# A change to a kernel

A Trainium2 kernel in raw Bass. Each change is traced through the code before it is run; then its result is given, and at the end why.

## The inputs

From the reference program:

~~~python
D_MODEL = 1024
BATCH = 1
SEQ = 512
DEPTH = 2
N_MIXERS = 2
EPS = 1e-6
SSM_EXPAND = 2
SSM_D_INNER = SSM_EXPAND * D_MODEL
SSM_HEAD_DIM = 64
SSM_HEADS = SSM_D_INNER // SSM_HEAD_DIM
SSM_GROUPS = 8
SSM_HEADS_PER_GROUP = SSM_HEADS // SSM_GROUPS
SSM_STATE = 128
SSM_CONV = 4
SSM_CHUNK = 128
SSM_BC_DIM = SSM_GROUPS * SSM_STATE
SSM_CONV_DIM = SSM_D_INNER + 2 * SSM_BC_DIM
SSM_IN_DIM = SSM_D_INNER + SSM_CONV_DIM + SSM_HEADS
ATT_HEAD_DIM = 64
ATT_Q_HEADS = D_MODEL // ATT_HEAD_DIM
ATT_KV_HEADS = 4
ATT_GQA = ATT_Q_HEADS // ATT_KV_HEADS
ATT_WIDTH = ATT_Q_HEADS * ATT_HEAD_DIM
ATT_KV_WIDTH = ATT_KV_HEADS * ATT_HEAD_DIM
ATT_IN_DIM = 2 * ATT_WIDTH + 2 * ATT_KV_WIDTH
WINDOW = 128
ATT_BLOCK = 128
ROPE_THETA = 500000.0
ROPE_DIM = ATT_HEAD_DIM // 4
N_SSM_LAYERS = (DEPTH + 1) // 2
N_ATT_LAYERS = DEPTH // 2
DEPTH_2 = 1
GDN_HEADS = 4
GDN_HEAD_DIM = 128
MLSTM_HEADS = 4
MLSTM_HEAD_DIM = 128
GDN_W = GDN_HEADS * GDN_HEAD_DIM
CONV_WIDTH = 4
GDN_CHUNK = 64
def setup_inputs(seed=0):
    out = dict(first_inputs(seed))
    for name, value in second_inputs(seed + 1).items():
        if name != "x":
            out[name + "_2"] = value
    return out
def setup_inputs(seed=0):
    import zlib
    import numpy as np
    out = dict(_drawn_inputs(seed))
    spreads = {}
    factors = {'att_sinks': 7.412,
     'norm_mix_w_2': 8.0,
     'gdn_norm_w_2': 22.122,
     'mlstm_i_bias_2': 41.374,
     'mlstm_norm_w_2': 64.0,
     'norm_xa_w_2': 22.646,
     'norm_mem_w_2': 22.414,
     'norm_ffn_w_2': 64.0,
     'peer_u_2': 2.676,
     'norm_final_w_2': 32.342}
    for name, (base, spread) in spreads.items():
        noise = np.random.default_rng([zlib.crc32(name.encode()), seed]).standard_normal(out[name].shape)
        drawn = base * np.exp(spread * noise) if base else spread * noise
        out[name] = __import__('jax').numpy.asarray(drawn.astype(out[name].dtype))
    for name, factor in factors.items():
        out[name] = (out[name] * factor).astype(out[name].dtype)
    return out
~~~

## The kernel

This version passes the check below. Parts that the changes do not touch are left out, as marked.

~~~python
from contextlib import ExitStack
import concourse.bass as bass
from concourse import mybir
F32 = mybir.dt.float32
F32R = mybir.dt.float32r
U32 = mybir.dt.uint32
I32 = mybir.dt.int32
ALU = mybir.AluOpType
ACT = mybir.ActivationFunctionType
AX = mybir.AxisListType
P = 128
SEQ = 512
TT = SEQ // P
D = 1024
DT = D // P
EPS = 1e-6
RING = 4
UNIT = 1024
H_AT, PARTS_AT = 122, 154
DI = 2048
HEADS, HD = 32, 64
# ... lines 22 to 24 left out
XS_T, BC_T = DI // P, GROUPS * STATE // P
CM_T = XS_T + 2 * BC_T
QH, KVH, AD = 16, 4, 64
QW, KVW = QH * AD, KVH * AD
# ... lines 29 to 32 left out
GH, GD = 4, 128
MH, MD = 4, 128
MEM = 256
# ... lines 36 to 39 left out
    def __init__(self, eng, sem, start=0):
        self.eng, self.sem, self.n, self.turn = eng, sem, start, None
# ... lines 42 to 51 left out
        self.turn, self.n = (i, per, self.n), 0
    def end_loop(self, count):
        _, per, base = self.turn
        assert self.n == per
        self.turn, self.n = None, base + count * per
class Machine:
    def __init__(self, nc, ctx, ins, out):
        self.nc, self.ins, self.out = nc, ins, out
        self.spent = []
        self.steps_at = {}
        self.unit = 0
        self.streamed = 0
        self.banks = [ctx.enter_context(nc.psum_tensor(f"bank{i}", [P, 512], F32)) for i in range(8)]
# ... lines 65 to 68 left out
        self.w_split = ctx.enter_context(nc.semaphore("w_split"))
        self.w_held = ctx.enter_context(nc.semaphore("w_held"))
        self.w_used = ctx.enter_context(nc.semaphore("w_used"))
        self.split = 0
        self.parts = None
        self.dve_step = ctx.enter_context(nc.semaphore("dve_step"))
# ... lines 75 to 77 left out
        self.ident = sb("ident", [P, P])
# ... lines 79 to 81 left out
        self.after = sb("after", [P, P])
# ... lines 83 to 86 left out
        self.kept = nc.dram_tensor("xa_kept", [2, P, MT * D], F32, kind="Internal").ap()
    def sem(self, scope, name):
        handle = self.nc.alloc_semaphore(name)
        scope.callback(self.spent.append, handle)
        return handle
    def clear_signals(self):
        self.nc.clear_and_free_semaphores(self.spent)
        self.nc.all_engine_barrier()
        self.spent = []
    def open_parts(self, scope):
        self.parts = scope.enter_context(self.nc.sbuf_tensor(f"w_parts_{self.unit}", [P, 2, 2, UNIT], F32R))
    def at(self, kb, name, shape, dtype=F32):
        return self.nc.alloc_sbuf_tensor_at(name, shape, dtype, offset=self.floor + int(kb * 1024))
    def place_parts(self):
        self.parts = self.at(PARTS_AT, f"w_parts_{self.unit}", [P, 2, 2, UNIT], F32R)
    def steps(self, eng, sem):
        return Steps(eng, sem, self.steps_at.get(id(sem), 0))
    def keep(self, steps):
        self.steps_at[id(steps.sem)] = steps.n
# ... lines 106 to 110 left out
    def col(self, name, i=0, n=1):
        at = self.ins["col_at"][name] + i
        return self.cols[:, at:at + n]
def stream_weights(m, sp, n):
# ... lines 115 to 130 left out
def split_weights(m, pool, n):
# ... lines 132 to 134 left out
    def four(i, first, fresh):
        for s in range(RING):
# ... lines 137 to 141 left out
            high, low = (m.parts[:, s % 2, x, :] for x in range(2))
# ... lines 143 to 151 left out
def split_ahead(m, pool, n, parts=None, pause=None):
    for u in range(m.split, m.split + n):
        high, low = ((m.parts if parts is None else parts)[:, u % 2, x, :] for x in range(2))
# ... lines 155 to 161 left out
        pool.tensor_tensor(low, m.ring[:, u % RING, :], high, ALU.subtract).then_inc(m.w_split, 1)
    m.split += n
PASSES = ((0, 0), (0, 1), (1, 0))
def columns_out(m, pe, n, rhs, width, free, free0, banks):
    u0 = m.unit
    m.unit += n
    with pe.Fori(0, n // RING) as i:
        for s in range(RING):
            pe.wait_ge(m.w_split, i * RING + (u0 + s + 1))
            pe.wait_ge(free, i * RING + (free0 + s))
            mm = column(m, pe, s, rhs, banks[s][:, 0:width])
            mm.then_inc(m.w_used, 1)
def column(m, pe, s, rhs, out, ready=None):
    for k in range(DT):
        if ready is not None:
            pe.wait_ge(ready, k + 1)
        for a, b in PASSES:
            mm = pe.matmul(out, m.parts[:, s % 2, a, k * P:(k + 1) * P], rhs[b][:, k, :],
                           start=(k == 0 and (a, b) == PASSES[0]), stop=(k == DT - 1 and (a, b) == PASSES[-1]))
# ... lines 181 to 187 stand in the diff
            m.unit += 1
            pe.wait_ge(m.w_split, u + 1)
            if ready is not None and c == 0:
                pe.wait_ge(ready, 2 * kk + 2)
# ... lines 192 to 197 stand in the diff
                                       m.parts[:, u % 2, b, (k % 2) * 512:(k % 2 + 1) * 512],
                                       start=(k == 0 and (a, b) == PASSES[0]),
                                       stop=(k == kt - 1 and (a, b) == PASSES[-1]), skip_group_check=True)
                if kk == kt // 2 - 1:
                    if t < tiles - 1:
                        mm.then_inc(done, 1)
            mm.then_inc(m.w_used, 1)
            after(c, kk)
def wait_tokens(m, eng, u0, kt, tiles, done, c, t):
    if t < tiles - 1:
        eng.wait_ge(done, (tiles - 1) * c + t + 1)
    else:
        eng.wait_ge(m.w_used, u0 + (c + 1) * kt // 2)
class NormTurn:
    def __init__(self, m, c, name, src, turned, gain, tiles, width, banks, kb, kb_diag):
        self.m, self.src, self.turned = m, src, turned
        self.gain, self.tiles, self.width, self.banks = gain, tiles, width, banks
# ... lines 215 to 217 left out
        sem = lambda n: m.sem(c, f"{name}_{n}")
        self.sums_ready, self.mean_ready, self.rstd_ready, self.diag_ready = sem("sums"), sem("mean"), sem("rstd"), sem("diag")
        self.turned_in_bank, self.high_ready, self.turned_ready = sem("bank"), sem("high"), sem("turned")
# ... lines 221 to 240 left out
    def tensor(self, pe, ks):
        pe.wait_ge(self.diag_ready, self.tiles)
        for k in ks:
            if k >= len(self.banks):
                pe.wait_ge(self.turned_ready, k - len(self.banks) + 1)
            for t in range(self.tiles):
                mm = pe.matmul(self.banks[k % len(self.banks)][:, t * P:(t + 1) * P], self.src[:, t, k * P:(k + 1) * P],
                               self.diag[:, t, :], start=True, stop=True)
            mm.then_inc(self.turned_in_bank, 1)
    def scalar_turned(self, act):
        for k in range(self.width // P):
            act.wait_ge(self.turned_in_bank, k + 1)
            act.activation(self.turned[0][:, k, :], self.banks[k % len(self.banks)][:, 0:self.tiles * P], ACT.Copy,
                           scale=self.gain(k)).then_inc(self.high_ready, 1)
    def vector_turned(self, dve):
        for k in range(self.width // P):
            dve.wait_ge(self.high_ready, k + 1)
            dve.scalar_tensor_tensor(self.turned[1][:, k, :], self.banks[k % len(self.banks)][:, 0:self.tiles * P], self.gain(k),
                                     self.turned[0][:, k, :], ALU.mult, ALU.subtract).then_inc(self.turned_ready, 1)
# ... lines 260 to 264 left out
        self.squared, self.mean_ready, self.ready = (m.sem(c, name + x) for x in ("_squared", "_mean", "_ready"))
# ... lines 266 to 280 left out
    def scalar(self, act):
        act.wait_ge(self.mean_ready, 1)
        act.activation(self.stat[:, 0, :], self.stat[:, 2, :], ACT.Sqrt).then_inc(self.ready, 1)
        act.wait_ge(self.ready, 1)
class RowOf:
    def __init__(self, m, c, name, kb, rms, bank):
        self.m, self.rms, self.bank = m, rms, bank
        self.diag = m.at(kb, name + "_diag", [P, TT, P])
        self.row = m.at(kb + 2, name + "_row", [P, SEQ])
        self.diag_ready, self.done = m.sem(c, name + "_diag"), m.sem(c, name + "_done")
# ... lines 291 to 294 left out
    def tensor(self, pe):
        pe.wait_ge(self.diag_ready, TT)
        for t in range(TT):
            mm = pe.matmul(self.bank[:, t * P:(t + 1) * P], self.m.ones[:, :], self.diag[:, t, :], start=True, stop=True)
        mm.then_inc(self.done, 1)
# ... lines 300 to 302 left out
class Turn:
    def __init__(self, m, c, name, src, h, gain, bank):
        self.m, self.src, self.h, self.gain, self.bank = m, src, h, gain, bank
        self.in_bank, self.high_ready, self.ready = (m.sem(c, name + x) for x in ("_in_bank", "_high", "_ready"))
    def tensor(self, pe, k, t):
        mm = pe.transpose(self.bank(k)[:, t * P:(t + 1) * P], self.src[:, t, k * P:(k + 1) * P], self.m.ident[:, :])
        if t == TT - 1:
            mm.then_inc(self.in_bank, 1)
    def scalar(self, act, k):
        act.wait_ge(self.in_bank, k + 1)
        act.activation(self.h[0][:, k, :], self.bank(k)[:, :], ACT.Copy, scale=self.gain(k)).then_inc(self.high_ready, 1)
    def vector(self, dve, k):
        dve.wait_ge(self.high_ready, k + 1)
        dve.scalar_tensor_tensor(self.h[1][:, k, :], self.bank(k)[:, :], self.gain(k), self.h[0][:, k, :],
                                 ALU.mult, ALU.subtract).then_inc(self.ready, 1)
LOWER, UPPER = 0, 4
GATED_AHEAD = 4
AHEAD = 2
class Out:
    def __init__(self, m, c, name, kt, lhs, lhs_ready, h, gain):
        self.m, self.kt, self.lhs, self.lhs_ready = m, kt, lhs, lhs_ready
        self.out_done, self.added = m.sem(c, name + "_out_done"), m.sem(c, name + "_added")
        self.u0 = m.unit
        self.turn = Turn(m, c, name + "_turn", m.resid, h, gain, self.turn_bank)
    def bank_of(self, ch, t):
        return self.m.banks[(UPPER, LOWER)[ch] + t]
    def wait(self, eng, ch, t):
        wait_tokens(self.m, eng, self.u0, self.kt, TT, self.out_done, ch, t)
class PlainOut(Out):
# ... lines 332 to 340 stand in the diff
                pe.wait_ge(self.added, TT)
# ... lines 342 to 348 stand in the diff
                if t == 0:
                    pe.wait_ge(self.turn.ready, k - 3)
                self.turn.tensor(pe, k, t)
    def vector(self, dve, step):
        for ch in range(2):
            for t in range(TT):
                self.wait(dve, ch, t)
                here = self.m.resid[:, t, ch * 512:(ch + 1) * 512]
                dve.tensor_tensor(here, here, self.bank_of(ch, t)[:, :], ALU.add).then_inc(self.added, 1)
# ... lines 358 to 376 left out
    def __init__(self, m, c, name, kt, lhs, lhs_ready, h, gain, rms, y, junk, kb, post, extra=None):
        super().__init__(m, c, name, kt, lhs, lhs_ready, h, gain)
        self.rms, self.y, self.junk, self.extra = rms, y, junk, extra
# ... lines 380 to 384 left out
        self.gain_loaded, self.squared, self.weighed, self.half_mean, self.root_ready = (
            m.sem(c, name + x) for x in ("_gain_loaded", "_squared", "_weighed", "_half_mean", "_root"))
# ... lines 387 to 390 left out
    def tensor(self, pe, before_bank=nothing, beside=nothing):
        tokens_out(self.m, pe, 2, self.kt, self.lhs, TT, self.out_done, before_bank, self.bank_of, self.lhs_ready, beside)
        for t in range(TT):
            pe.wait_ge(self.added, t + 1)
            for k in range(DT):
                if t == 0 and k >= 4:
                    pe.wait_ge(self.weighed, TT + k - 3)
                self.turn.tensor(pe, k, t)
# ... lines 399 to 454 left out
        block = c.enter_context(nc.Block())
        @block.sync
        def _(sp):
            load_tokens(m, sp, 0)
            sp.dma_start(m.cols[:, :], m.ins["cols"]).then_inc(m.cols_loaded, 16)
# ... lines 460 to 484 left out
        buffers = mamba_out_attention_in(m, z_gate, mem_h)
# ... lines 486 to 522 left out
        self.m, self.width, self.banks = m, width, banks
        self.w = m.at(kb, name + "_w", [P, DT, width])
        self.parts = m.at(kb + 1, name + "_w_parts", [P, 2, DT, width], F32R)
        self.narrow = m.at(kb + 3, name + "_narrow", [P, SEQ])
        self.loaded, self.split, self.done, self.copied = (m.sem(c, f"{name}_{n}") for n in
                                                           ("loaded", "split", "done", "copied"))
    def tensor(self, pe, h):
        wide, turned = self.banks
# ... lines 531 to 541 left out
    def scalar(self, act, dst, rms):
        act.wait_ge(self.done, 1)
        act.activation(self.narrow[0:self.width, :], self.banks[0][0:self.width, :], ACT.Copy).then_inc(self.copied, 1)
        act.wait_ge(self.done, 2)
        for t in range(TT):
            act.activation(dst[:, t, :], self.banks[1][:, t * self.width:(t + 1) * self.width], ACT.Copy, scale=rms.of(t))
def mamba_in(m, z_gate, conved, dt_raw, rows):
    nc, ins = m.nc, m.ins
    ZC = DI // 512
    with ExitStack() as c:
        sem = lambda n: m.sem(c, n)
# ... lines 553 to 556 left out
        rms = RootMean(m, c, "ssm_norm", 110, 1)
        row = RowOf(m, c, "ssm_rstd", 111, rms, m.banks[LOWER + 3])
        turn = Turn(m, c, "ssm_turn", m.resid, h, lambda k: m.col("pre_norm0", k), lambda k: m.banks[UPPER + k % 4])
# ... lines 560 to 564 left out
        block = c.enter_context(nc.Block())
# ... lines 566 to 578 left out
        def _(pool):
            split_weights(m, pool, 4 * ZC + CM_T)
            split_small(pool, raw.w, raw.parts, raw.loaded, raw.split)
# ... lines 582 to 590 left out
            def before_bank(ch, t):
                if ch == 1 and t == 0:
                    pe.wait_ge(turn.ready, DT)
                if ch >= 2:
                    pe.wait_ge(z_read, 4 * (ch - 2) + t + 1)
# ... lines 596 to 604 left out
        def _(dve):
            step = m.steps(dve, m.dve_step)
            for k in range(DT):
                turn.vector(dve, k)
            rms.vector(dve, step)
            row.vector_diag(dve)
            row.vector(dve, step)
            convolve(m, dve, step, CM_T, u1, "ssm_conv_w", "ssm_conv_b", row.row[:, :], acc, silu_done, conv_done)
            m.keep(step)
# ... lines 614 to 932 left out
    nc, ins = m.nc, m.ins
    qk, v, gate = (m.at(33, "att_qk", [P, TT, QW + KVW]), m.at(53, "att_v", [P, TT, KVW]), m.at(57, "att_gate", [P, TT, QW]))
    with ExitStack() as c:
        turned = [m.at(33 + 32 * x, f"ssm_y_{y}", [P, XS_T, SEQ], F32R) for x, y in enumerate(("high", "low"))]
# ... lines 937 to 939 left out
        kt = XS_T
# ... lines 941 to 943 left out
        rms = RootMean(m, c, "att_norm", 97.25, 1)
# ... lines 945 to 950 left out
        block = c.enter_context(nc.Block())
        @block.sync
        def _(sp):
            out.sync(sp)
            stream_weights(m, sp, kt)
            project.sync(sp)
        @block.gpsimd
        def _(pool):
            split_weights(m, pool, kt)
            split_ahead(m, pool, RING, pause=(out.added, TT))
            split_weights(m, pool, project.units - RING)
# ... lines 962 to 969 left out
            def beside(ch, kk):
                if ch == 0 and kk < kt // 2 - TURNED_FIRST // 2:
                    turn_gated(range(2 * kk + TURNED_FIRST, 2 * kk + TURNED_FIRST + 2))
# ... lines 973 to 1006 left out
    def __init__(self, m, c, name, src, turned, tiles, width, banks, gain=None):
        self.gain = gain
        self.m, self.src, self.turned, self.tiles, self.width, self.banks = m, src, turned, tiles, width, banks
        self.turned_in_bank = m.sem(c, name + "_bank")
        self.high_ready = m.sem(c, name + "_high")
        self.turned_ready = m.sem(c, name + "_turned")
# ... lines 1013 to 1018 left out
    def tensor(self, pe, ks):
        for k in ks:
            if k >= len(self.banks):
                pe.wait_ge(self.turned_ready, k - len(self.banks) + 1)
            for t in range(self.tiles):
                mm = pe.transpose(self.banks[k % len(self.banks)][:, t * P:(t + 1) * P], self.src[:, t, k * P:(k + 1) * P],
                                  self.m.ident[:, :])
            mm.then_inc(self.turned_in_bank, 1)
    def scalar_turned(self, act):
        for k in range(self.width // P):
            act.wait_ge(self.turned_in_bank, k + 1)
            act.activation(self.turned[0][:, k, :], self.banks[k % len(self.banks)][:, 0:self.tiles * P], ACT.Copy,
                           scale=self.gain(k) if self.gain else 1.0)\
               .then_inc(self.high_ready, 1)
    def vector_turned(self, dve):
        for k in range(self.width // P):
            dve.wait_ge(self.high_ready, k + 1)
            bank = self.banks[k % len(self.banks)][:, 0:self.tiles * P]
            if self.gain:
                dve.scalar_tensor_tensor(self.turned[1][:, k, :], bank, self.gain(k), self.turned[0][:, k, :],
                                         ALU.mult, ALU.subtract).then_inc(self.turned_ready, 1)
            else:
                dve.tensor_tensor(self.turned[1][:, k, :], bank, self.turned[0][:, k, :], ALU.subtract)\
                   .then_inc(self.turned_ready, 1)
def attention(m, qk, v, gate, mem_h):
    nc = m.nc
    turned = m.at(73, "att_turned", [P, (QW + KVW) // P, SEQ])
# ... lines 1046 to 1050 left out
        sem = lambda n: m.sem(c, n)
        self.m, self.qk, self.v, self.gate, self.h, self.h_ready, self.rms, self.u0 = m, qk, v, gate, h, h_ready, rms, u0
# ... lines 1053 to 1058 left out
        self.done, self.read, self.pos_loaded, self.sin_ready, self.ang_ready = (
            sem("att_in_done"), sem("att_in_read"), sem("att_pos_loaded"), sem("att_sin_ready"), sem("att_ang_ready"))
    def bank_of(self, ch, t):
        return self.m.banks[(UPPER, LOWER)[ch % 2] + t]
# ... lines 1063 to 1066 left out
        def before_bank(ch, t):
            if ch == 0:
                pe.wait_ge(self.h_ready, max(2, t + 1))
            if ch >= 2:
                pe.wait_ge(self.read, TT * (ch - 2) + t + 1)
# ... lines 1072 to 1077 left out
        qk, v, gate = self.qk, self.v, self.gate
        act.wait_ge(self.ang_ready, 1)
        act.activation(self.ang[:, 3:5, :, :], self.ang[:, 1:3, :, :], ACT.Sin).then_inc(self.sin_ready, 1)
        for ch in range(self.CH):
# ... lines 1082 to 1109 left out
        c2 = round((2 * math.pi - c1) * 2.0 ** 19) / 2.0 ** 19
# ... lines 1111 to 1131 left out
def attention_core(m, qk, v, gate, turned, mem_h):
# ... lines 1133 to 1135 left out
    with ExitStack() as c:
        sem = lambda n: m.sem(c, n)
# ... lines 1138 to 1163 left out
        block = c.enter_context(nc.Block())
        @block.sync
        def _(sp):
            sp.dma_start(sinks[:, :], m.row("att_sinks", QH)).then_inc(sink_loaded, 16)
            stream_weights(m, sp, N)
            sp.wait_ge(side_copied, copies_before(max(turn_after)) + 2)
            sp.dma_start(m.kept[0], mem_v[:, :, :].rearrange("p t d -> p (t d)")).then_inc(side_stored, 16)
            sp.wait_ge(side_copied, N + len(turn_after))
            sp.dma_start(m.kept[1], mem_k[:, :, :].rearrange("p k n -> p (k n)")).then_inc(side_stored, 16)
            sp.wait_ge(side_stored, 32)
        @block.gpsimd
        def _(pool):
            pool.memset(mask[:, :], 0.0).then_inc(mask_made, 1)
            pool.wait_ge(mask_made, 1)
            pool.affine_select(out=mask[:, 0:P], in_=mask[:, 0:P], compare_op=ALU.is_gt, fill=1e30, base=0,
                               pattern=[[1, P]], channel_multiplier=-1)
            pool.affine_select(out=mask[:, P:], in_=mask[:, P:], compare_op=ALU.is_ge, fill=1e30, base=0,
                               pattern=[[-1, P]], channel_multiplier=1).then_inc(mask_made, 1)
            split_weights(m, pool, N)
            split_ahead(m, pool, AHEAD)
# ... lines 1184 to 1257 left out
        def _(dve):
            step = m.steps(dve, m.dve_step)
            def least(u):
# ... lines 1261 to 1265 left out
                for b in range(2):
                    bank = m.banks[2 * (u % 2) + b][:, :].rearrange("p (x k) -> p x k", x=2)[:, :, lo:]
                    here = dve.scalar_tensor_tensor(
# ... lines 1269 to 1301 left out
        def _(act):
# ... lines 1303 to 1314 left out
            for u in range(N):
# ... lines 1316 to 1329 left out
                if u in turn_after:
                    half, t = turn_after[u]
                    act.wait_ge(side_turned, 2 * half + t + 1)
                    act.activation(mem_v[:, t, half * 512:(half + 1) * 512], side[:, :], ACT.Copy).then_inc(side_copied, 1)
            turned_copy(N - 1)
MT = MEM // P
HC_T = 3 * GH + 2 * MH
NL = 2 * GH
def hybrid(m, qk, gate):
    nc = m.nc
    with ExitStack() as c:
        sb = lambda n, s, d=F32: c.enter_context(nc.sbuf_tensor(n, s, d))
        conved = sb("hyb_conved", [P, HC_T, SEQ])
        h_gate = sb("hyb_gate", [P, TT, D])
        v_one = sb("hyb_v_one", [P, TT, MH, MD + 1])
        small = sb("hyb_small", [P, TT, 16])
        rows = m.at(121, "hyb_rows", [P, 4, GH])
        attention_out_hybrid_in(m, qk, gate, conved, h_gate, v_one, small, rows)
        mixed = sb("hyb_mixed", [P, TT, GH + MH, GD])
        gates = Gates(m, c, small, rows[:, 2:4, :])
# ... lines 1350 to 1359 stand in the diff
    with ExitStack() as c:
        sem = lambda n: m.sem(c, n)
        parts = [m.at(73 + 16 * x, f"att_turned_{y}", [P, DT, SEQ], F32R) for x, y in enumerate(("high", "low"))]
        h = [m.at(H_AT + 16 * x, f"hyb_h_{y}", [P, DT, SEQ], F32R) for x, y in enumerate(("high", "low"))]
        kt = DT
        turn = PlainTurn(m, c, "att_oturn", att_gate, parts, TT, QW, m.banks[LOWER:LOWER + 4])
        rms = RootMean(m, c, "hyb_norm", 105, 1)
        out = NormedOut(m, c, "att_o", kt, parts, turn.turned_ready, h, lambda k: m.col("norm_mix", k), rms, qk[:, :, 0:D],
# ... lines 1368 to 1371 left out
        done, read, rows_loaded = sem("hyb_in_done"), sem("hyb_in_read"), sem("hyb_rows_loaded")
# ... lines 1373 to 1376 left out
        bank_of = lambda ch, t: m.banks[(UPPER, LOWER)[ch % 2] + t]
        block = c.enter_context(nc.Block())
        @block.sync
        def _(sp):
            out.sync(sp)
            sp.dma_start(raw.w[:, :, :], ins["hyb_w_small"]).then_inc(raw.loaded, 16)
            for n, name in enumerate(("gdn_dt_bias", "gdn_a_log", "mls_i_bias", "mls_f_bias")):
                sp.dma_start(rows[:, n, :], m.row(name, GH)).then_inc(rows_loaded, 16)
            stream_weights(m, sp, kt + CH * DT // 2 + HC_T)
        @block.gpsimd
        def _(pool):
            split_ahead(m, pool, kt - AHEAD)
            split_ahead(m, pool, RING, pause=(out.added, TT))
            split_small(pool, raw.w, raw.parts, raw.loaded, raw.split)
            split_weights(m, pool, CH * DT // 2 + HC_T - RING)
        @block.tensor
        def _(pe):
            turn.tensor(pe, range(4))
            out.tensor(pe, beside=lambda ch, kk: turn.tensor(pe, (2 * kk + 4, 2 * kk + 5)) if ch == 0 and kk < 2 else None)
            def before_bank(ch, t):
                if ch == 0:
                    pe.wait_ge(out.turn.ready, max(2, t + 1))
                if ch >= 2:
                    pe.wait_ge(read, TT * (ch - 2) + t + 1)
# ... lines 1401 to 1409 left out
        def _(dve):
            step = m.steps(dve, m.dve_step)
            turn.vector_turned(dve)
            out.vector(dve, step)
            row.vector_diag(dve)
            dve.memset(v_one[:, :, :, MD:MD + 1], 1.0)
            row.vector(dve, step)
            convolve(m, dve, step, HC_T, u1, "hyb_conv_w", None, row.row[:, :], acc, silu_done, conv_done)
            dve.wait_ge(rows_loaded, 64)
            m.keep(step)
        @block.scalar
        def _(act):
            turn.scalar_turned(act)
            out.scalar(act)
            for ch in range(CH):
                for t in range(TT):
                    wait_tokens(m, act, u0, DT, TT, done, ch, t)
                    bank, rstd = bank_of(ch, t)[:, :], rms.of(t)
# ... lines 1428 to 1440 left out
def delta_net(m, c, conved, mixed, small, gates, rows, norm):
    nc = m.nc
    sb = lambda n, s, d=F32: c.enter_context(nc.sbuf_tensor(n, s, d))
    q_ch, k_ch = conved[:, 0:GH, :], conved[:, GH:2 * GH, :]
    k_tok = sb("gdn_k", [P, TT, GH, GD])
    v_tok = sb("gdn_v", [P, TT, GH, GD])
    k_in = sb("gdn_k_in", [P, TT, GH, GD])
# ... lines 1448 to 1488 left out
        sem = lambda n: m.sem(cb, n)
# ... lines 1490 to 1506 left out
        def bank_of(stage, ch):
            return (ones_side if stage <= SQUARED or stage % 2 else other_side)[ch]
        block = cb.enter_context(nc.Block())
# ... lines 1510 to 1735 left out
        sem = lambda n: m.sem(cb, n)
        w_done, old_done, new_ready, sum_done, new_done, state_ready, out_read = (
            sem("gdn_w_done"), sem("gdn_old_done"), sem("gdn_new_ready"), sem("gdn_state_sum_done"), sem("gdn_new_done"),
            sem("gdn_state_ready"), sem("gdn_out_read"))
        gates.place(W3, far_part)
        block = cb.enter_context(nc.Block())
# ... lines 1742 to 1744 left out
        def _(act):
            for t in range(TT - 1):
                act.wait_ge(out_read, t + 1)
                norm.scalar_squares(act, t, 0)
            gates.scalar_weights(act, m.banks[3])
            act.wait_ge(out_read, TT)
            norm.scalar_squares(act, TT - 1, 0)
# ... lines 1752 to 1805 left out
class Gates:
# ... lines 1807 to 1857 left out
    def vector_turned(self, dve, step, bank_g, bank_b):
        dve.wait_ge(self.pe_p, 2)
        dve.tensor_copy(self.G, bank_g[0:MH, :])
        step(dve.tensor_copy(self.B, bank_b[0:MH, :]))
        dve.sem_inc(self.dve_p, 1)
# ... lines 1863 to 1894 left out
class HeadNorm:
    def __init__(self, m, c, mixed, gate, q_inv):
        sem = lambda n: m.sem(c, "hyb_hnorm_" + n)
        self.m, self.mixed, self.gate, self.q_inv = m, mixed, gate, q_inv
# ... lines 1899 to 1906 stand in the diff
        for h in range(GH):
            src = self.acc[:, t, h, 0:MD] if which else self.mixed[:, t, h, :]
            last = act.activation(self.junk[which][:, t % 2, h, :], src, ACT.Square,
                                  scale=self.den[:, t, 2, h:h + 1] if which else 1.0, accum_out=self.sums[:, which, t, h:h + 1])
        last.then_inc(self.squared, 1)
    def vector_stat(self, dve, step, which, tiles, n):
        dve.wait_ge(self.squared, n)
        st = self.stat[:, :, which, tiles, :].rearrange("p s t h -> p s (t h)")
# ... lines 1915 to 1919 left out
        if which == 0:
            step(dve.reciprocal(st[:, 1, :], st[:, 1, :]))
            dve.tensor_tensor(st[:, 2, :], st[:, 1, :], self.q_inv[:, :], ALU.mult).then_inc(self.mean_ready, 1)
        else:
            dve.reciprocal(st[:, 2, :], st[:, 1, :]).then_inc(self.mean_ready, 1)
# ... lines 1925 to 1928 left out
    def part(self, t, which):
        heads = slice(GH * which, GH * which + GH)
        src = self.acc[:, t, :, 0:MD] if which else self.mixed[:, t, heads, :]
# ... lines 1932 to 1936 left out
    def scalar_scale(self, act, t):
# ... lines 1938 to 1941 left out
        last.then_inc(self.scaled, 1)
    def gpsimd_gate(self, pool, t):
        _, here, gate, _ = self.part(t, 0)
        flat = here.rearrange("p h d -> p (h d)")
        pool.wait_ge(self.scaled, t + 1)
        pool.tensor_tensor(flat, flat, gate, ALU.mult).then_inc(self.gated, 1)
    def gpsimd(self, pool, step, t, n):
        src, here, gate, _ = self.part(t, 1)
        pool.wait_ge(self.mixed_ready, t + 2)
        pool.tensor_tensor(here, src, gate.rearrange("p (h d) -> p h d", h=MH), ALU.mult)
        pool.wait_ge(self.rstd_ready, n)
        step(self.factor_made(pool, t))
        pool.tensor_tensor(here, here, spread(self.factor(t), GD), ALU.mult).then_inc(self.gated, 1)
    def vector_last(self, dve, step, n):
        src, here, gate, rstd = self.part(TT - 1, 1)
        dve.wait_ge(self.rstd_ready, n)
        step(self.factor_made(dve, TT - 1))
# ... lines 1959 to 1966 stand in the diff
    k_end = sb("mls_k_end", [P, TT, MH, MD])
    weights, M_diag = gates.weights, gates.M_diag
    fade = sb("mls_fade", [P, TT, MH, P])
# ... lines 1970 to 1972 left out
    with ExitStack() as cb:
        sem = lambda n: m.sem(cb, n)
        m_done, gap_ready, fade_ready, low_ready, qk_done, p_ready = (sem("mls_m_done"), sem("mls_gap_ready"), sem("mls_fade_ready"),
                                                                    sem("mls_low_ready"), sem("mls_qk_done"), sem("mls_p_ready"))
        kv_done, intra_done, inter_done, inter_read, out_read, state_ready = (
            sem("mls_kv_done"), sem("mls_intra_done"), sem("mls_inter_done"), sem("mls_inter_read"), sem("mls_out_read"),
# ... lines 1979 to 1988 stand in the diff
            def kv(ch):
                for h in range(MH):
                    mm = pe.matmul(two(kv_at[ch] + h // 2)[:, h % 2, :], k_end[:, ch, h, :], v_one[:, ch, h, :],
                                   start=True, stop=True)
                mm.then_inc(kv_done, 1)
            def intra(ch):
                for h in range(MH):
                    mm = pe.matmul(two(intra_at[ch] + h // 2)[:, h % 2, :], fade[:, ch, h, :], v_one[:, ch, h, :],
                                   start=True, stop=True)
                mm.then_inc(intra_done, 1)
# ... lines 1999 to 2003 left out
            for ch in range(TT):
                pe.matmul(m.banks[ch][:, :], m.ones[:, :], M_diag[:, ch, :, :].rearrange("p h n -> p (h n)"),
                          start=True, stop=True).then_inc(m_done, 1)
            for h in range(MH):
                for t in range(TT):
                    mm = pe.transpose(m.banks[4 + h][:, t * P:(t + 1) * P], k_ch[:, h, t * P:(t + 1) * P], m.ident[:, :])
                mm.then_inc(turned, 1)
# ... lines 2011 to 2024 left out
            kv(2)
            pe.wait_ge(state_ready, 2)
# ... lines 2027 to 2037 stand in the diff
                act.wait_ge(m_done, ch + 1)
                for h in range(MH):
                    gap = act.activation(fade[:, ch, h, :], m.banks[ch][:, h * P:(h + 1) * P], ACT.Relu,
                                         bias=gates.minus_g[:, ch * MH + h:ch * MH + h + 1])
                gap.then_inc(gap_ready, 1)
                act.wait_ge(gap_ready, ch + 1)
                act.activation(fade[:, ch, :, :], fade[:, ch, :, :], ACT.Exp, scale=-1.0).then_inc(fade_ready, 1)
            for h in range(MH):
                act.wait_ge(turned, h + 1)
                for t in range(TT):
                    cp = act.activation(k_end[:, t, h, :], m.banks[4 + h][:, t * P:(t + 1) * P], ACT.Copy,
                                        scale=gates.w_end[:, t * MH + h:t * MH + h + 1])
                cp.then_inc(k_ready, 1)
            def weigh(ch):
                act.wait_ge(inter_done, ch)
                for h in range(MH):
                    rd = act.activation(acc[:, ch, h, :], two(inter_at[ch] + h // 2)[:, h % 2, :], ACT.Copy,
                                        scale=weights[:, 0, ch * MH + h:ch * MH + h + 1])
                rd.then_inc(inter_read, 1)
            norm.scalar_rstd(act, 0, slice(0, TT), 1)
            for t in range(TT):
                norm.scalar_scale(act, t)
            weigh(1)
# ... lines 2061 to 2069 stand in the diff
            split_ahead(m, pool, AHEAD)
            for ch in range(TT):
                pool.wait_ge(fade_ready, ch + 1)
                pool.tensor_tensor(fade[:, ch, :, :], fade[:, ch, :, :], again(m.upto[:, :], MH), ALU.mult).then_inc(low_ready, 1)
            for t in range(TT):
# ... lines 2075 to 2080 stand in the diff
            step = m.steps(dve, m.dve_step)
            per_head = lambda n, ch: spread(weights[:, n, ch * MH:(ch + 1) * MH], MD + 1)
            def states(ch):
# ... lines 2084 to 2097 left out
            def chunk(ch):
# ... lines 2099 to 2110 left out
                dve.sem_inc(out_read, 1)
                step(dve.scalar_tensor_tensor(d[:, 0, :], a[:, :, MD], -1.0, a[:, :, MD], ALU.mult, ALU.max))
                step(dve.tensor_tensor(d[:, 1, :], d[:, 0, :], weights[:, 1, mine], ALU.max))
                dve.reciprocal(d[:, 2, :], d[:, 1, :]).then_inc(norm.mixed_ready, 1)
                if ch > 0:
                    norm.vector_stat(dve, step, 1, tile(ch - 1), TT + ch)
            norm.vector_stat(dve, step, 0, slice(0, TT), TT)
# ... lines 2118 to 2120 left out
                dve.scalar_tensor_tensor(fade[:, ch, :, :], m.banks[ch][:, :].rearrange("p (h n) -> p h n", h=MH),
                                         MD ** -0.5, fade[:, ch, :, :], ALU.mult, ALU.mult).then_inc(p_ready, 1)
            states(0)
# ... lines 2124 to 2183 stand in the diff
    m.clear_signals()
    return o_ch
def cross_core(m, q_ch, k_ch, v_tok, o_ch, rms):
# ... lines 2187 to 2193 left out
    with ExitStack() as c:
# ... lines 2195 to 2198 left out
        scale = m.at(37, "xa_scale", [P, 2, TT])
        high_ready = sem("xa_o_high_ready")
        scores_done, max_ready, exp_done, p_ready, turned, turn_read, out_done = (
# ... lines 2202 to 2205 left out
        def _(pool):
            pool.wait_ge(exp_done, N)
            split_ahead(m, pool, AHEAD)
# ... lines 2209 to 2244 left out
        def _(dve):
            step = m.steps(dve, m.dve_step)
            def low(j):
# ... lines 2248 to 2268 left out
        def _(act):
            def high(j):
# ... lines 2271 to 2448 left out
    def scalar(self, act, pair):
        here = slice(2 * pair, 2 * pair + 2)
        act.wait_ge(self.mean_ready, pair + 1)
        act.activation(self.stat[:, 0, here], self.stat[:, 2, here], ACT.Sqrt).then_inc(self.ready, 1)
        act.wait_ge(self.ready, pair + 1)
# ... lines 2454 to 2662 left out
        def _(sp):
            stream_weights(m, sp, DT)
            sp.dma_start(gain[0][:, :], m.row("norm_ffn", D)).then_inc(gain_loaded, 16)
            sp.dma_start(queries.keys[:, :, :], ins["peer_keys"]).then_inc(queries.keys_loaded, 16)
            stream_weights(m, sp, HP)
            sp.wait_ge(queries.scores_done, HP)
            sp.dma_start(gain[1][:, :], m.row("norm_ffn", D)).then_inc(gain_loaded, 16)
            sp.wait_ge(m.w_split, all_units)
            experts.sync(sp)
# ... lines 2672 to 3025 left out
~~~

## The check

Each version is built for the chip and then run in the instruction-level simulator with its race detector on. The run must end, and the outputs must be finite and agree with the reference within bounds. A version can fail by a data race, a semaphore race, a deadlock, NaN or inf, wrong values, a read of memory that it has not written, or a refusal by the build. The simulator fills memory that was never written with NaN and refuses most reads of bytes that still belong to an earlier tile.

## Change 1, to the kernel above

~~~diff
--- before.py
+++ after.py
@@ -181,7 +181,9 @@
     return mm
 def nothing(c, at):
     pass
-def tokens_out(m, pe, chunks, kt, lhs, tiles, done, before_bank, bank_of, ready=None, after=nothing):
+def every_tile(c, kk, t):
+    pass
+def tokens_out(m, pe, chunks, kt, lhs, tiles, done, before_bank, bank_of, ready=None, after=nothing, between=every_tile):
     for c in range(chunks):
         for kk in range(kt // 2):
             u = m.unit
@@ -192,6 +194,7 @@
             for t in range(tiles):
                 if kk == 0:
                     before_bank(c, t)
+                between(c, kk, t)
                 for k in (2 * kk, 2 * kk + 1):
                     for a, b in PASSES:
                         mm = pe.matmul(bank_of(c, t)[:, :], lhs[a][:, k, t * P:(t + 1) * P],
@@ -332,9 +335,11 @@
     def __init__(self, m, c, name, kt, lhs, lhs_ready, h, gain, rms, junk):
         super().__init__(m, c, name, kt, lhs, lhs_ready, h, gain)
         self.rms, self.junk = rms, junk
+    def bank_of(self, ch, t):
+        return self.m.banks[LOWER + t if ch else UPPER + (t + 2) % 4]
     def turn_bank(self, k):
         return self.m.banks[UPPER + k % 4]
-    def tensor(self, pe, before_bank=nothing, beside=nothing):
+    def tensor(self, pe, before_bank=nothing, beside=nothing, between=every_tile):
         def after(ch, kk):
             beside(ch, kk)
             if ch == 1 and kk < 2:
@@ -342,7 +347,7 @@
                 for k in (2 * kk, 2 * kk + 1):
                     for t in range(TT):
                         self.turn.tensor(pe, k, t)
-        tokens_out(self.m, pe, 2, self.kt, self.lhs, TT, self.out_done, before_bank, self.bank_of, self.lhs_ready, after)
+        tokens_out(self.m, pe, 2, self.kt, self.lhs, TT, self.out_done, before_bank, self.bank_of, self.lhs_ready, after, between)
         for t in range(TT):
             pe.wait_ge(self.added, TT + t + 1)
             for k in range(4, DT):
@@ -1350,10 +1355,9 @@
         norm = HeadNorm(m, c, mixed, h_gate, gates.q_inv)
         with ExitStack() as c2:
             delta_net(m, c2, conved, mixed, small, gates, rows[:, 0:2, :], norm)
+        m.clear_signals()
         with ExitStack() as c2:
-            mlstm(m, c2, conved, mixed, v_one, gates, norm)
-        m.clear_signals()
-        buffers = hybrid_out_cross_in(m, mixed, h_gate, conved)
+            buffers = mlstm_out_cross_in(m, c2, conved, mixed, v_one, gates, norm, h_gate)
     return buffers
 def attention_out_hybrid_in(m, qk, att_gate, conved, gate, v_one, small, rows):
     nc, ins = m.nc, m.ins
@@ -1899,8 +1903,8 @@
         sb = lambda n, s: c.enter_context(m.nc.sbuf_tensor("hyb_hnorm_" + n, s, F32))
         self.sums, self.stat = sb("sums", [P, 2, TT, GH]), sb("stat", [P, 3, 2, TT, GH])
         self.junk = m.at(106, "hyb_hnorm_junk0", [P, 2, GH, GD]), m.at(H_AT, "hyb_hnorm_junk1", [P, 2, GH, GD])
-        self.mixed_ready, self.squared, self.mean_ready, self.rstd_ready, self.scaled, self.gated = (
-            sem("mixed"), sem("squared"), sem("mean"), sem("rstd"), sem("scaled"), sem("gated"))
+        self.mixed_ready, self.squared, self.mean_ready, self.rstd_ready, self.scaled, self.gated, self.last_gated = (
+            sem("mixed"), sem("squared"), sem("mean"), sem("rstd"), sem("scaled"), sem("gated"), sem("last_gated"))
     def scalar_squares(self, act, t, which):
         if t >= 2:
             act.wait_ge(self.squared, TT * which + t - 1)
@@ -1959,8 +1963,24 @@
         rstd = self.factor(TT - 1)
         for h in range(MH):
             dve.scalar_tensor_tensor(here[:, h, :], src[:, h, :], rstd[:, h:h + 1], gate[:, h * GD:(h + 1) * GD],
-                                     ALU.mult, ALU.mult)
-def mlstm(m, c, conved, mixed, v_one, gates, norm):
+                                     ALU.mult, ALU.mult).then_inc(self.last_gated, 1)
+class HeadTurn(PlainTurn):
+    def tensor_tile(self, pe, ks, ts):
+        for k in ks:
+            for t in ts:
+                mm = pe.transpose(self.banks[k][:, t * P:(t + 1) * P], self.src[:, t, k * P:(k + 1) * P], self.m.ident[:, :])
+            if ts[-1] == TT - 1:
+                mm.then_inc(self.turned_in_bank, 1)
+    def scalar_tiles(self, act, ks):
+        for k in ks:
+            act.wait_ge(self.turned_in_bank, k + 1)
+            act.activation(self.turned[0][:, k, :], self.banks[k][:, :], ACT.Copy, scale=self.gain(k)).then_inc(self.high_ready, 1)
+    def vector_tiles(self, dve, ks):
+        for k in ks:
+            dve.wait_ge(self.high_ready, k + 1)
+            dve.scalar_tensor_tensor(self.turned[1][:, k, :], self.banks[k][:, :], self.gain(k), self.turned[0][:, k, :],
+                                     ALU.mult, ALU.subtract).then_inc(self.turned_ready, 1)
+def mlstm_out_cross_in(m, c, conved, mixed, v_one, gates, norm, gate):
     nc = m.nc
     sb = lambda n, s, d=F32: c.enter_context(nc.sbuf_tensor(n, s, d))
     q_ch, k_ch = conved[:, 3 * GH:3 * GH + MH, :], conved[:, 3 * GH + MH:, :]
@@ -1979,10 +1999,29 @@
             sem("mls_state_ready"))
         turned, k_ready = sem("mls_turned"), sem("mls_k_ready")
         two = lambda n: m.banks[n][:, 0:2 * (MD + 1)].rearrange("p (h d) -> p h d", h=2)
-        kv_at, intra_at, inter_at = (4, 6, 4), (0, 2, 0, 2), (None, 6, 4, 6)
+        kv_at, intra_at, inter_at = (4, 6, 4), (0, 2, 0, 2), (None, 6, 4, 4)
         norm.acc, norm.den = acc, den
         tile = lambda t: slice(t, t + 1)
+        q_out, k_in, v_tok = m.at(0, "xa_q", [P, DT, SEQ]), m.at(81, "xa_k", [P, DT, MEM]), m.at(56, "xa_v", [P, MT, D])
+        parts = [m.at(16 * x, f"hyb_turned_{y}", [P, DT, SEQ], F32R) for x, y in enumerate(("high", "low"))]
+        xa_h = [m.at(H_AT + 16 * x, f"xa_h_{y}", [P, DT, SEQ], F32R) for x, y in enumerate(("high", "low"))]
+        rms = RootMean(m, cb, "xa_norm", 89, 2)
+        turn = HeadTurn(m, cb, "hyb_hturn", mixed[:, :, :, :].rearrange("p t h d -> p t (h d)"), parts, TT, D,
+                        [m.banks[n] for n in (6, 7, 0, 1, 2, 3, 0, 1)], lambda k: m.col("hyb_gains", k))
+        out = PlainOut(m, cb, "hyb_o", DT, parts, turn.turned_ready, xa_h, lambda k: m.col("norm_xa", k), rms, gate)
+        q_copied, kept_loaded = sem("xa_q_copied"), sem("xa_kept_loaded")
+        u_q = m.unit + DT
         block = cb.enter_context(nc.Block())
+        @block.sync
+        def _(sp):
+            stream_weights(m, sp, 2 * DT)
+            sp.wait_ge(intra_done, TT)
+            sp.dma_start(v_tok[:, :, :].rearrange("p t d -> p (t d)"), m.kept[0]).then_inc(kept_loaded, 16)
+            sp.wait_ge(m_done, TT)
+            sp.wait_ge(inter_read, TT - 1)
+            sp.wait_ge(norm.mixed_ready, TT)
+            sp.dma_start(k_in[:, :, :].rearrange("p k n -> p (k n)"), m.kept[1]).then_inc(kept_loaded, 16)
+            sp.wait_ge(kept_loaded, 32)
         @block.tensor
         def _(pe):
             at = lambda ch: slice(ch * P, (ch + 1) * P)
@@ -2027,11 +2066,39 @@
             inter(1)
             pe.wait_ge(out_read, 1)
             intra(2)
+            pe.wait_ge(norm.gated, TT)
+            pe.wait_ge(inter_read, 1)
+            turn.tensor_tile(pe, (0, 1), range(TT))
             pe.wait_ge(state_ready, 3)
             inter(2)
             pe.wait_ge(out_read, 2)
             intra(3)
+            pe.wait_ge(inter_read, 2)
             inter(3)
+            pe.wait_ge(out_read, 3)
+            turn.tensor_tile(pe, (2, 3), range(TT))
+            def before_bank(ch, t):
+                if ch == 0 and t >= 2:
+                    pe.wait_ge(inter_read, TT - 1)
+            def beside(ch, kk):
+                if (ch, kk) == (0, 0):
+                    pe.wait_ge(norm.gated, 2 * TT - 1)
+                    pe.wait_ge(out_read, TT)
+                    turn.tensor_tile(pe, (4, 5), range(TT - 1))
+                    pe.wait_ge(turn.turned_ready, 4)
+                    turn.tensor_tile(pe, (6, 7), range(TT - 1))
+            def between(ch, kk, t):
+                if (ch, kk, t) == (0, 1, TT - 1):
+                    pe.wait_ge(norm.last_gated, 1)
+                    turn.tensor_tile(pe, (4, 5, 6, 7), (TT - 1,))
+            out.tensor(pe, before_bank, beside, between)
+            for k in range(DT):
+                pe.wait_ge(m.w_split, m.unit + 1)
+                if k >= 4:
+                    pe.wait_ge(q_copied, k - 3)
+                column(m, pe, m.unit % RING, xa_h, m.banks[LOWER + k % 4][:, :], out.turn.ready if k == 0 else None)\
+                    .then_inc(m.w_used, 1)
+                m.unit += 1
         @block.scalar
         def _(act):
             for ch in range(TT):
@@ -2061,9 +2128,16 @@
             for t in range(TT):
                 act.wait_ge(norm.mixed_ready, t + 1)
                 norm.scalar_squares(act, t, 1)
+                if t == 0 or t == 2:
+                    turn.scalar_tiles(act, (t, t + 1))
                 if t + 2 < TT:
                     weigh(t + 2)
                 norm.scalar_rstd(act, 1, tile(t), t + 2)
+            turn.scalar_tiles(act, range(4, DT))
+            out.scalar(act)
+            for k in range(DT):
+                act.wait_ge(m.w_used, u_q + k + 1)
+                act.activation(q_out[:, k, :], m.banks[LOWER + k % 4][:, :], ACT.Copy).then_inc(q_copied, 1)
         @block.gpsimd
         def _(pool):
             step = m.steps(pool, m.pool_step)
@@ -2075,6 +2149,8 @@
                 norm.gpsimd_gate(pool, t)
             for t in range(TT - 1):
                 norm.gpsimd(pool, step, t, t + 2)
+            split_ahead(m, pool, DT - AHEAD)
+            split_weights(m, pool, DT)
             m.keep(step)
         @block.vector
         def _(dve):
@@ -2124,60 +2200,17 @@
             states(1)
             chunk(0)
             states(2)
-            for ch in range(1, TT):
-                chunk(ch)
+            chunk(1)
+            turn.vector_tiles(dve, (0, 1))
+            chunk(2)
+            chunk(3)
+            turn.vector_tiles(dve, (2, 3))
             norm.vector_stat(dve, step, 1, tile(TT - 1), 2 * TT)
             norm.vector_last(dve, step, TT + 1)
-            m.keep(step)
-def hybrid_out_cross_in(m, mixed, gate, conved):
-    nc, ins = m.nc, m.ins
-    q_ch, k_ch, v_tok = m.at(0, "xa_q", [P, DT, SEQ]), m.at(81, "xa_k", [P, DT, MEM]), m.at(56, "xa_v", [P, MT, D])
-    with ExitStack() as c:
-        sem = lambda n: m.sem(c, n)
-        turned = [m.at(90 + 16 * x, f"hyb_turned_{y}", [P, DT, SEQ], F32R) for x, y in enumerate(("high", "low"))]
-        h = [m.at(H_AT + 16 * x, f"xa_h_{y}", [P, DT, SEQ], F32R) for x, y in enumerate(("high", "low"))]
-        rms = RootMean(m, c, "xa_norm", 89, 2)
-        turn = PlainTurn(m, c, "hyb_hturn", mixed[:, :, :, :].rearrange("p t h d -> p t (h d)"), turned, TT, D,
-                         m.banks[LOWER:LOWER + 4], lambda k: m.col("hyb_gains", k))
-        out = PlainOut(m, c, "hyb_o", DT, turned, turn.turned_ready, h, lambda k: m.col("norm_xa", k), rms, gate)
-        q_copied, kept_loaded = sem("xa_q_copied"), sem("xa_kept_loaded")
-        u_q = m.unit + DT
-        block = c.enter_context(nc.Block())
-        @block.sync
-        def _(sp):
-            sp.dma_start(v_tok[:, :, :].rearrange("p t d -> p (t d)"), m.kept[0]).then_inc(kept_loaded, 16)
-            sp.dma_start(k_ch[:, :, :].rearrange("p k n -> p (k n)"), m.kept[1]).then_inc(kept_loaded, 16)
-            stream_weights(m, sp, 2 * DT)
-            sp.wait_ge(kept_loaded, 32)
-        @block.gpsimd
-        def _(pool):
-            split_ahead(m, pool, DT - AHEAD)
-            split_weights(m, pool, DT)
-        @block.tensor
-        def _(pe):
-            turn.tensor(pe, range(4))
-            out.tensor(pe, beside=lambda ch, kk: turn.tensor(pe, (2 * kk + 4, 2 * kk + 5)) if ch == 0 and kk < 2 else None)
-            for k in range(DT):
-                pe.wait_ge(m.w_split, m.unit + 1)
-                if k >= 4:
-                    pe.wait_ge(q_copied, k - 3)
-                column(m, pe, m.unit % RING, h, m.banks[LOWER + k % 4][:, :], out.turn.ready if k == 0 else None)\
-                    .then_inc(m.w_used, 1)
-                m.unit += 1
-        @block.vector
-        def _(dve):
-            step = m.steps(dve, m.dve_step)
-            turn.vector_turned(dve)
+            turn.vector_tiles(dve, range(4, DT))
             out.vector(dve, step)
             m.keep(step)
-        @block.scalar
-        def _(act):
-            turn.scalar_turned(act)
-            out.scalar(act)
-            for k in range(DT):
-                act.wait_ge(m.w_used, u_q + k + 1)
-                act.activation(q_ch[:, k, :], m.banks[LOWER + k % 4][:, :], ACT.Copy).then_inc(q_copied, 1)
-    return q_ch, k_ch, v_tok, rms
+    return q_out, k_in, v_tok, rms
 def cross_attention(m, q_ch, k_ch, v_tok, rms):
     o_ch = [m.at(90 + 16 * x, f"xa_o_{y}", [P, DT, SEQ], F32R) for x, y in enumerate(("high", "low"))]
     cross_core(m, q_ch, k_ch, v_tok, o_ch, rms)
~~~

### Trace

1. Hunks in diff order.
 - `tokens_out`: gains `between(c, kk, t)`, called after `before_bank` and before the matmuls of tile t.
 - `PlainOut`: `bank_of` now gives banks 6, 7, 4, 5 for chunk 0 and 0 to 3 for chunk 1; it passes `between` on.
 - `hybrid`: `clear_signals` moves ahead of the mLSTM block, and the two stages become one.
 - `HeadNorm`: new semaphore `last_gated`, incremented inside the `vector_last` head loop.
 - `HeadTurn`: per-tile transposes, plus explicit k lists for ACT and DVE.
 - mLSTM setup: `inter_at[3]` goes from 6 to 4; new `parts` at 0 and 16 KiB, `xa_h` at 122 and 138, `q_out` at 0, `k_in` at 81, `v_tok` at 56; a sync queue is added.
 - PE, ACT, Pool and DVE queues: turning, projection and weight splitting are woven in. The old block is removed and the return names change.

2. Does the moved clear wipe live semaphores? `m.sem` appends to `spent` only through `scope.callback`. `gates` and `norm` live in the outer `c`, still open, so only the semaphores of scopes already closed are cleared. `norm.squared` (4 after delta net) survives, and the later waits on TT + ch fit it.

3. SBUF at 0 to 32 KiB. If `conved` is the first allocation at the floor, it spans 40 KiB, and `q_ch` (heads 12 to 15) is 24 to 32 KiB. The low `parts` for k = 4..7 fall on it. Their DVE writes follow `chunk(3)`, whose `inter_read` 3 comes after `inter(3)`, the last printed user of those heads. High k = 0..7 and low k = 0..3 fall on delta-net channels, finished a block earlier. `q_out` overlays high `parts`, but each copy waits `m.w_used` at `u_q + k + 1`, after every projection matmul on PE. Placement of the other scope tensors rests on left-out lines.

4. The DMA into `v_tok` waits `intra_done` 4. On PE, kv(0..2) and intra(0..3) are then complete, so `v_one` is free. `k_in` waits `m_done` 4, `inter_read` 3 and `mixed_ready` 4. What exactly lies at 81 to 89 KiB is not printed, so nothing more can be claimed. The closing `wait_ge(kept_loaded, 32)` counts both DMAs fully.

5. PSUM on the early turns. inter(1) uses banks 6 and 7; k = 0, 1 go there after `inter_read` 1, so ACT has drained them. inter(2) uses 4 and 5. inter(3) now uses them too, guarded by the new `pe.wait_ge(inter_read, 2)`. k = 2, 3 go to banks 0 and 1 after `out_read` 3, which covers intra(2). Those banks are clear.

6. Do ACT, DVE and PE block each other?
 - ACT t=0: `mixed_ready` 1, squares, then `turned_in_bank` 1 and 2. PE needs `out_read` 1, `gated` 4 and `inter_read` 1, and all precede this point on their producers.
 - PE then does inter(2), since `states(2)` stands before `chunk(1)`; ACT does weigh(2) and waits for the statistic from `chunk(1)`, which needs `squared` 5, already given.
 - t=1: weigh(3) needs inter(3), which needs `out_read` 2 and `inter_read` 2, both available.
 - t=2: `turned_in_bank` 3, 4 need `out_read` 3 from `chunk(2)`, whose statistic needs `squared` 6 from t=1.
 - t=3: `chunk(3)` needs `squared` 7, incremented before ACT's turn copies; then DVE takes `high_ready` 3 and 4. No cycle shows.

7. PSUM in the projection. Chunk 0, tiles 0 and 1, take banks 6 and 7; the kk=0 wait is `turned_ready` 2, which ends both readers of k = 0, 1. Tiles 2 and 3 take banks 4 and 5 after `inter_read` 3. After kk=0, `beside` waits `out_read` 4 for banks 2 and 3 (intra(3)), writes tiles 0..2 of k = 4, 5, then waits `turned_ready` 4 before reusing 0 and 1 for k = 6, 7. Chunk 1 starts in bank 0 only after kk=3 waited `turned_ready` 8. Banks are in order.

8. Who writes the SBUF source of those transposes? `mixed` heads 0..3 come from `gpsimd_gate`, four increments of `gated`, matched by `wait_ge(norm.gated, TT)`. Heads 4..7 of tiles 0..2 come from three `gpsimd` calls, bringing `gated` to 7, matched by `2 * TT - 1`. Heads 4..7 of tile 3 are written by `vector_last`, so that wait must be counted separately.

9. In `vector_last`, `for h in range(MH): dve.scalar_tensor_tensor(here[:, h, :], ...).then_inc(self.last_gated, 1)`. The increment sits inside the loop: h=0 brings the value to 1, h=1 to 2, h=2 to 3, h=3 to 4. PE does `pe.wait_ge(norm.last_gated, 1)` and at once `turn.tensor_tile(pe, (4, 5, 6, 7), (TT - 1,))`.
 - k=4 reads mixed head 4, written by h=0: ordered.
 - k=5, 6, 7 read heads 5, 6, 7, written by h=1, 2, 3: value 1 says nothing about them.

10. Can another wait cover heads 5..7? Before this point PE has waited `gated` 7 (Pool), `out_read` 4 (in `chunk(3)`), `turned_ready` 4 (from `vector_tiles((2, 3))`, before `vector_last`), `inter_read` 3, and `w_split` for kk=1. Pool's printed work ahead of those splits is `norm.gpsimd` for t = 0..2, whose `rstd_ready` waits reach only 4, while `vector_last` waits for 5; nothing printed makes Pool wait for `vector_last`. The next DVE signal PE waits for is `turned_ready` 6, after the reads. DVE queue order binds DVE instructions, not PE reads: the Trainium skill's architecture page calls engines independent processors that synchronize only through semaphores. So DVE writes of `mixed[:, 3, 5..7, :]` are concurrent with PE reads of the same bytes.

11. Remaining places. `turned_in_bank` for k = 4..7 is raised only when `ts[-1] == TT - 1`, once each in k order, so ACT's waits 5..8 match whole banks. `gate` as junk is written only after the projection sums exist, after all gating that should feed them. Removed waits on turned banks are replaced as in step 7. These places close on the printed lines.

12. Weighing. The bank reuse and the queue interleaving hold, and no build rule is seen broken. The missing order on three of the four last heads exists on every schedule as far as declared dependencies go, and timing does not help: PE needs only the first of four consecutive DVE instructions. Stale values could follow, but a race detector meets the unordered read first. The forecast is a data race on the tile-3 mLSTM heads of `mixed`.

Verdict before the run: it fails with a data race (chance of passing: 5 in 100).

### Result

The version failed with a data race.

~~~text
RaceCondition: Single-core race (core 0)
READ(hyb_mixed) without proper synchronization with prior op WRITE(hyb_mixed) which is DVE instruction #968, but this READ is only synchronized with DVE instructions through #967.
Prior Instruction I-9601 : DVE TensorScalarPtr out=[dt.float32@hyb_mixed_set+3712:[[4096, 128], [1, 128]]] in=[dt.float32@mls_acc_set+1677:[[2064, 128], [1, 128]], dt.float32@mls_den_set+61:[[64, 128], [1, 1]], dt.float32@hyb_gate_set+3712:[[4096, 128], [1, 128]]] op0=AluOpType.mult reverse0=False op1=AluOpType.mult reverse1=False apply_transpose=False is_tensor_scalar_addr=False is_scalar_tensor_tensor=True is_tensor_tensor_scan=False negate_second_output=False  update:S[hyb_hnorm_last_gated]++1
Current Instruction I-8756 :  PE Matmult out=[dt.float32@bank3_set+384:[[512, 128], [1, 128]]] in=[dt.float32@ident_set:[[128, 128], [1, 128]], dt.float32@hyb_mixed_set+3712:[[4096, 128], [1, 128]]] start_tensor_calc=True stop_tensor_calc=True is_transpose=True tile_size=(128, 128) tile_position=(0, 0)  update:S[hyb_hturn_bank]++1
~~~

## Trying a fix

Step 9 found this fault. Offset 3712 is tile 3 (3072) plus head 5 (640): DVE #968 is the `h=1` write, and `last_gated` at 1 covers only #967, `h=0`. The read into bank3 at 384 is `k=5`, tile 3. The wait must count all `MH` increments.

~~~diff
--- before.py
+++ after.py
@@ -2090,5 +2090,5 @@
             def between(ch, kk, t):
                 if (ch, kk, t) == (0, 1, TT - 1):
-                    pe.wait_ge(norm.last_gated, 1)
+                    pe.wait_ge(norm.last_gated, MH)
                     turn.tensor_tile(pe, (4, 5, 6, 7), (TT - 1,))
             out.tensor(pe, before_bank, beside, between)
~~~

Each of the four head writes increments `last_gated` once, so the value `MH` orders all of them before the tile-3 transposes of k = 4 to 7. The DVE reaches those writes without needing these transposes, so the longer wait closes no cycle. The remaining risk is a second fault hidden by the first, most likely in the placement of `v_tok`, `k_in` or `parts`, which rests on left-out lines. A pass is likely. Chance of passing: 86 in 100.

The patched version passed the check.

The run confirms that the patched version ends with good outputs and no reported race; it was not run on a chip. The patch cures the fault: all four head writes precede the reads. It gives up the overlap of the first tile-3 transposes with the later head writes. One increment on the last head, with the wait left at 1, would also do. The forecast's placement risk was a guess at left-out lines.

## Why change 1 failed

The deciding rule is that a wait covers only the increments it counts. It comes from the code, and the message confirms it. Before the change the turning stood in a separate block, entered after the mLSTM block had closed, so `vector_last` needed no signal of its own. The Trainium skill's architecture page calls unsynced access to the same memory a real hazard. A chip could therefore transpose bytes of heads 5 to 7 that were there before `vector_last` wrote them (not run).

The trace in hindsight. Steps 9 and 10 decided it, and the message names step 9's second case. One detail of step 10 is false: the `w_split` value for kk=1 does not come from splits behind `norm.gpsimd`. The printed `split_ahead(m, pool, AHEAD)` with `AHEAD = 2` stands before the fade loop and already splits the units of kk=0 and kk=1; of the two, only the later `split_ahead(m, pool, DT - AHEAD)` follows `norm.gpsimd`. That wait therefore orders even less, and the step's conclusion stands.

Steps 3, 4 and 11 rest partly on left-out lines (other tensors' placement, the bytes at 81 KiB, the use of `gate` as junk). The patched version keeps all those lines and passes, so in the simulator those doubts close. The same holds for the bank reuse and queue interleaving of steps 5 to 7.

To carry over. When a change adds a semaphore whose `then_inc` sits inside a loop and another engine waits on it, compare the wait value with the number of increments up to and including the last write that the reads need, instruction by instruction.
